# A change to a kernel

A Trainium2 kernel in raw Bass. Each change is traced through the code before it is run; then its result is given, and at the end why.

## The inputs

From the reference program:

~~~python
D_MODEL = 1024
BATCH = 1
SEQ = 512
DEPTH = 1
SSM_WIDTH = D_MODEL // 2
SSM_GROUP = 16
SSM_GROUPS = SSM_WIDTH // SSM_GROUP
SSM_STATE = 64
DT_MIN = 1e-3
DT_MAX = 1e-1
MLA_HEADS = 8
MLA_NOPE = 64
MLA_ROPE = 32
MLA_V = 64
MLA_Q_LORA = 384
MLA_KV_LORA = 256
ROPE_THETA = 10000.0
Q_BLOCK = 128
N_BRANCHES = 2
IN_SPLITS = [SSM_WIDTH,
             SSM_WIDTH + MLA_Q_LORA,
             SSM_WIDTH + MLA_Q_LORA + MLA_KV_LORA,
             SSM_WIDTH + MLA_Q_LORA + MLA_KV_LORA + MLA_ROPE]
IN_WIDTH = SSM_WIDTH + MLA_Q_LORA + MLA_KV_LORA + MLA_ROPE + N_BRANCHES * D_MODEL
MEM_TOKENS = 256
MEM_HEADS = 4
MEM_HEAD_DIM = D_MODEL // MEM_HEADS
PEER_HEADS = 8
PEER_N_KEYS = 128
PEER_EXPERTS = PEER_N_KEYS * PEER_N_KEYS
PEER_KEY_DIM = 256
PEER_HALF = PEER_KEY_DIM // 2
PEER_TOPK = 16
PEER_TOKEN_BLOCK = 128
NORM_EPS = 1e-6
kernel_name = "hybrid_s5_mla_peer_encoder"
~~~

The reference program's inputs, by name, type and shape:

~~~text
x: float32 [1, 512, 1024]
mem: float32 [1, 256, 1024]
positions: int32 [1, 512]
g_mix: float32 [1, 1024]
w_in: float32 [1, 1024, 3232]
b_gate: float32 [1, 2048]
ssm_lam_re: float32 [1, 2, 32, 64]
ssm_lam_im: float32 [1, 2, 32, 64]
ssm_log_dt: float32 [1, 2, 32]
ssm_b_re: float32 [1, 2, 32, 64, 16]
ssm_b_im: float32 [1, 2, 32, 64, 16]
ssm_c_re: float32 [1, 2, 32, 16, 64]
ssm_c_im: float32 [1, 2, 32, 16, 64]
ssm_d: float32 [1, 512]
w_ssm_glu: float32 [1, 512, 2048]
g_q_lora: float32 [1, 384]
w_uq: float32 [1, 384, 768]
g_kv_lora: float32 [1, 256]
w_ukv: float32 [1, 256, 1024]
w_mla_o: float32 [1, 512, 1024]
w_out: float32 [1, 1024, 1024]
g_mem_q: float32 [1, 1024]
g_mem_kv: float32 [1, 1024]
w_mem_q: float32 [1, 1024, 1024]
w_mem_kv: float32 [1, 1024, 2048]
w_mem_o: float32 [1, 1024, 1024]
g_peer: float32 [1, 1024]
w_peer_q: float32 [1, 1024, 2048]
peer_sub_keys: float32 [1, 8, 2, 128, 128]
peer_u: float32 [1, 16384, 1024]
peer_v: float32 [1, 16384, 1024]
g_final: float32 [1024]
~~~

## The kernel

This version passes the check below. Parts that the changes do not touch are left out, as marked.

~~~python
import math
from contextlib import ExitStack
import numpy as np
import concourse.bass as bass
import concourse.mybir as mybir
F32 = mybir.dt.float32
F32R = mybir.dt.float32r
I32 = mybir.dt.int32
U32 = mybir.dt.uint32
ALU = mybir.AluOpType
ACT = mybir.ActivationFunctionType
AX = mybir.AxisListType
P = 128
T, D = 512, 1024
NT, KD = T // P, D // P
# ... lines 16 to 25 left out
MT, MH, MD = 256, 4, 256
PH, NK, KH, TOPK = 8, 128, 128, 16
NHS = 2 * PH
NG = NT * PH
VEC = {}
# ... lines 31 to 33 left out
    VEC[_n] = (_at, _w)
    _at += _w
NVEC = _at
# ... lines 37 to 47 left out
SLAB = 2048
URING, VRING = 8, TOPK
# ... lines 50 to 64 left out
def psum_jobs():
# ... lines 66 to 82 left out
    for i in range(NH * NT + 3):
        h, qt = divmod(i, NT)
# ... lines 85 to 90 left out
        if i >= 3 and (i - 3) % NT == NT - 1:
            j.append(("O", (i - 3) // NT))
    for i in range(KD):
        j += [("gs", i), ("gm", i), ("val", i), ("gate", i), ("mla", i)]
# ... lines 95 to 110 stand in the diff
    u = []
    for i in range(KD):
        u += [(("gs", i), [("gs", i)], False), (("gm", i), [("gm", i)], False),
              (("glu", i), [("val", i), ("gate", i)], False), (("mla", i), [("mla", i)], False)]
    u += [(("out", n), [("out", n, 0), ("out", n, 1)], True) for n in range(4)]
# ... lines 116 to 122 stand in the diff
         (("c", 0), ("cq", 1)), (("c", 1), ("ckv", 0)), (("c", 2), ("kr",)),
         (("ukv",), ("K", NH - 2))]
    for i in range(KD):
        s.append((("gates", i), ("split", "gm", i)))
        s.append((("mix", i), ("split", "mla", i)))
    for kind in ("out", "mk", "mv"):
# ... lines 129 to 133 left out
def rows(w, lo, hi):
    return w[:, lo:hi].rearrange("(k p) n -> p k n", p=P)
def encoder_layer(nc, x, mem, positions, g_mix, w_in, b_gate, ssm_lam_re, ssm_lam_im, ssm_log_dt,
# ... lines 137 to 140 left out
    with ctx:
        def sb(name, *shape, dt=F32):
            return ctx.enter_context(nc.sbuf_tensor(name, list(shape), dt))
        def sem(name):
            return ctx.enter_context(nc.semaphore(name))
# ... lines 146 to 150 left out
        vec = sb("vec", P, NVEC)
        stat = sb("stat", P, 104)
        H = sb("H", P, NT, D)
# ... lines 154 to 157 left out
        XN, XNr = shared("XN", NT * D, "XNr")
        FTm, FTr = shared("FT", KD * T, "FTr")
        FT = FTm[:, :].rearrange("p (k t) -> p k t", k=KD)
        slabs = sb("slabs", P, SLOTS * SLAB)
        WS, WSr = shared("WS", 2 * SLAB, "WSr")
        R, Rr = shared("R", 28416, "Rr")
        xn = XN[:, :].rearrange("p (t d) -> p t d", t=NT)
        def reg(lo, *shape, base=R, parts=P):
            n = int(np.prod(shape))
            v = base[0:parts, lo:lo + n]
            names = "abcd"[:len(shape)]
            if len(shape) > 1:
                v = v.rearrange(f"p ({' '.join(names)}) -> p {' '.join(names)}",
                                **dict(zip(names, shape)))
            return v
# ... lines 173 to 217 left out
        mixtmp = [[reg(16384 + 512 * (5 * q + i), T) for i in range(5)] for q in range(2)]
        mixTs = [reg(12288, KD, T, base=Rr), reg(4608, KD, T, base=Rr)]
        memx = reg(0, 2, D)
        memTs = [reg(26368, KD, MT, base=Rr), reg(22528, KD, MT, base=Rr)]
# ... lines 222 to 233 stand in the diff
        gprow = reg(23040, D)
        gfrow = reg(24064, D)
        prod = reg(25088, D)
        sc1, cand1 = reg(26112, NK), reg(26368, TOPK * TOPK)
# ... lines 238 to 248 left out
        ex = reg(27632, TOPK)
        idx = [reg(27648 + TOPK * i, TOPK).bitcast(U32) for i in range(NT)]
        gate = [reg(27712 + TOPK * i, TOPK) for i in range(2)]
        wgt = [reg(27744 + TOPK * i, TOPK) for i in range(2)]
# ... lines 253 to 258 stand in the diff
        slab_in = [sem(f"slab_in{i}") for i in range(SLOTS)]
        ld_u = [sem(f"ld_u{i}") for i in range(URING)]
        ld_v = [sem(f"ld_v{i}") for i in range(VRING)]
# ... lines 262 to 268 stand in the diff
        args_done, trig_done, table_done = [sem(n) for n in ("args_done", "trig_done", "table_done")]
        vb_done, ext_done, w_done, s_done, yg_done, pow_done = [
            sem(n) for n in ("vb_done", "ext_done", "w_done", "s_done", "yg_done", "pow_done")]
        decay_set, scanned = sem("decay_set"), sem("scanned")
        lat_sq, lat_var, lat_std, lat_done = [sem(n) for n in ("lat_sq", "lat_var", "lat_std", "lat_done")]
        rope_arg, rope_sin, kr_done, qk_done = [sem(n) for n in ("rope_arg", "rope_sin", "kr_done", "qk_done")]
        negmax, p_done = sem("negmax"), sem("p_done")
        mix_done = sem("mix_done")
        x_hi, f_hi, f_lo = sem("x_hi"), sem("f_hi"), sem("f_lo")
        w_hi, w_lo = sem("w_hi"), sem("w_lo")
        mnegmax, mp_done = sem("mnegmax"), sem("mp_done")
        qw_in, q_filled, q_copied, s_filled, s_copied = [
            sem(n) for n in ("qw_in", "q_filled", "q_copied", "s_filled", "s_copied")]
        idx_ready, gates_neg, gates_exp = [sem(n) for n in ("idx_ready", "gates_neg", "gates_exp")]
# ... lines 283 to 288 stand in the diff
        uses = [sum(1 for i in range(len(jobs)) if i % 8 == b) for b in range(8)]
        def take(pe, key):
# ... lines 291 to 296 left out
        def await_full(eng, key):
            b, n = place[key]
            eng.wait_ge(filled[b], n + 1)
            return ps[b]
        def empty(key):
            return drained[place[key][0]]
        def await_drained(eng, key):
            b, n = place[key]
            eng.wait_ge(drained[b], n + 1)
        plan = slab_plan()
# ... lines 307 to 353 left out
        def await_slab(pe, key):
            n = slab_no[key]
            pe.wait_ge(slab_in[n % SLOTS], slab_need[n])
        units = split_units()
        unit_no = {k: i for i, (k, _, _) in enumerate(units)}
        def unit(key):
# ... lines 360 to 371 left out
            if whole:
                base, at, step = (FTr, WSr)[no % 2], 0, SLAB
            else:
                base, at, step = WSr, SLAB * (no % 2), SLAB // 2
# ... lines 376 to 391 left out
        qw = slab(("pq", 0), 8, 256)
# ... lines 393 to 397 left out
        def _(sp):
# ... lines 399 to 436 left out
            for k in range(3):
                src = w_uq[P * k:P * k + P, :].rearrange("p (h n) -> p h n", h=NH)
                sp.dma_start(wuq[:, k, :, 0:QD], src).then_inc(d_wuq, 16)
                sp.dma_start(wuq[:, k, :, QD:QD + 16], src[:, :, NOPE + 16:QD]).then_inc(d_wuq, 16)
                sp.dma_start(wuq[:, k, :, QD + 16:P], src[:, :, NOPE:NOPE + 16]).then_inc(d_wuq, 16)
            sp.dma_start(posb, positions[0].partition_broadcast(P)).then_inc(d_pos, 16)
            sp.dma_start(H[:, :, :], x[0].rearrange("(t p) d -> p t d", p=P)).then_inc(d_res, 16)
            for n in range(6, len(plan)):
                if plan[n][0] == ("mk", 0):
# ... lines 446 to 455 stand in the diff
            for t in range(NT):
                sp.wait_ge(final_done, t + 1)
                sp.dma_start(out[0, P * t:P * t + P, :], xn[:, t, :]).then_inc(d_out, 16)
# ... lines 459 to 465 stand in the diff
        def _(act):
            own = [0]
            def settle(ins):
                own[0] += 1
                ins.then_inc(c_act, 1)
                act.wait_ge(c_act, own[0])
            def copy_out(key, dst, src, scale=1.0):
                act.activation(dst, src, ACT.Copy, scale=scale).then_inc(empty(key), 1)
            def squares(part, src, scratch, kind=None):
                k, tiles = PARTS[part]
                for t in tiles:
                    if part == 0:
# ... lines 478 to 484 stand in the diff
                lo, hi = 16 * k + tiles[0], 16 * k + tiles[-1] + 1
                act.activation(stat[:, 8 + lo:8 + hi], stat[:, 4 + lo:4 + hi], ACT.Sqrt).then_inc(std_done, 1)
            def high(key, dst, src, scale=1.0):
                act.activation(dst, src, ACT.Copy, scale=scale).then_inc(x_hi, 1)
            def split(no):
                if no >= len(units):
                    return
                src, (hi, lo) = unit(units[no][0])
                await_slab(act, unit_slab(units[no][0]))
                await_place(act, no)
                act.activation(hi, src, ACT.Copy).then_inc(w_hi, 1)
# ... lines 496 to 557 left out
            def decays(q):
                if q:
                    act.wait_ge(scanned, q)
                for g in range(GB):
                    n = GB * q + g
                    ins = act.activation(M8[:, g, :], mask, ACT.Copy, scale=sm[:, 12, n:n + 1])
# ... lines 564 to 592 left out
            for q in range(G // 4):
                b = await_full(act, ("yt", q))
                for g in range(4):
                    ins = act.activation(ytok[:, :, 64 * q + 16 * g:64 * q + 16 * g + 16],
# ... lines 597 to 618 left out
            def exponentials(i, key, width, bufs, negs, scale, base, tkey):
                b = await_full(act, (key, i))
                act.wait_ge(negs, i + 1)
                if i >= 2:
                    await_full(act, (tkey, i - 2))
                act.activation(bufs[i % 2], b[:, 0:width], ACT.Exp, scale=scale,
                               bias=stat[:, base + i % 4:base + i % 4 + 1],
                               accum_out=stat[:, base + 4 + i % 4:base + 5 + i % 4]).then_inc(empty((key, i)), 1)
            head_in(0)
            for i in range(NH * NT + 3):
                if i < NH * NT:
                    exponentials(i, "S", T, Pm, negmax, QD ** -0.5, 80, "PT")
                if 2 <= i < NH * NT + 2:
                    h, qt = divmod(i - 2, NT)
# ... lines 633 to 653 left out
            for i in range(KD):
# ... lines 655 to 664 left out
                act.activation(s[0], b[:, :], ACT.Sigmoid).then_inc(empty(("gate", i)), 1)
                split(4 * i + 4)
                split(4 * i + 5)
            for n in range(2, 6):
                split(unit_no[("out", 0)] + n)
                if n == 3:
                    act.wait_ge(d_mem, 16)
# ... lines 672 to 678 stand in the diff
                split(unit_no[("mv", 0)] + n)
            split(unit_no[("mq", 0)])
            split(unit_no[("mq", 1)])
            for q in range(4):
# ... lines 683 to 725 stand in the diff
                act.activation(ex, cv, ACT.Exp, bias=nmx, accum_out=esum).then_inc(gates_exp, 1)
            def gelu_of(g):
                act.wait_ge(dots, (g + 1) * TOPK)
                act.activation(gel, act_row, ACT.Gelu_apprx_tanh).then_inc(gelu_done, 1)
            def diagonals(g, t, first=False, slots=range(TOPK)):
                act.wait_ge(w_ready, g + 1)
                for s in slots:
                    if not first or s >= DRING:
                        act.wait_ge(v_summed, g * TOPK + (s - DRING + 1))
                    act.activation(diag[s % DRING], ident, ACT.Copy,
                                   scale=wgt[t % 2][:, s:s + 1]).then_inc(diag_done, 1)
# ... lines 737 to 751 left out
                        gelu_of(g + 1)
# ... lines 753 to 762 stand in the diff
                head(h)
# ... lines 764 to 767 left out
        def _(dve):
            own = [0]
            def step(ins):
                own[0] += 1
                ins.then_inc(c_dve, 1)
                dve.wait_ge(c_dve, own[0])
# ... lines 774 to 779 left out
            def low(key, dst, src, hi, scale=None):
                highs[0] += 1
                dve.wait_ge(x_hi, highs[0])
                if scale is None:
                    ins = dve.tensor_tensor(dst, src, hi, ALU.subtract)
                else:
                    ins = dve.scalar_tensor_tensor(dst, src, scale, hi, ALU.mult, ALU.subtract)
                ins.then_inc(empty(key), 1)
            def low_features(name, key, parts, width):
                for k in range(KD):
                    b = await_full(dve, (key, k))
                    c = VEC[name][0] + k
                    low((key, k), parts[1][:, k, :], b[:, 0:width], parts[0][:, k, :], vec[:, c:c + 1])
            def split(no):
                if no >= len(units):
                    return
                src, (hi, lo) = unit(units[no][0])
                await_slab(dve, unit_slab(units[no][0]))
                await_place(dve, no)
                dve.wait_ge(w_hi, no + 1)
                dve.tensor_tensor(lo, src, hi, ALU.subtract).then_inc(w_lo, 1)
            def normalise(part, src, dst):
                k, tiles = PARTS[part]
                lo, hi = 16 * k + tiles[0], 16 * k + tiles[-1] + 1
                dve.wait_ge(sq_done, part + 1)
                dve.tensor_scalar(stat[:, 4 + lo:4 + hi], stat[:, lo:hi], 1.0 / D, EPS,
                                  ALU.mult, ALU.add).then_inc(var_done, 1)
                dve.wait_ge(std_done, part + 1)
                step(dve.reciprocal(stat[:, 12 + lo:12 + hi], stat[:, 8 + lo:8 + hi]))
                for t in tiles:
                    c = stat[:, 16 * k + 12 + t:16 * k + 13 + t]
                    dve.tensor_scalar(dst[:, t, :], src[:, t, :], c, None, ALU.mult).then_inc(xn_done, 1)
# ... lines 812 to 832 left out
            dve.tensor_copy(vec[:, :], b[:, 0:NVEC]).then_inc(empty(("vec",)), 1)
# ... lines 834 to 983 left out
            def turn(src, dsts):
                step(dve.tensor_tensor(tA[64:96, :], src[64:96, :], TAB[64:96, :], ALU.mult))
                step(dve.tensor_tensor(tB[64:96, :], src[96:128, :], TAB[96:128, :], ALU.mult))
                return [dve.tensor_tensor(d[64:96, :], tA[64:96, :], tB[64:96, :], ALU.add) for d in dsts]
# ... lines 988 to 1004 left out
            for i in range(NH * NT + 3):
# ... lines 1006 to 1009 left out
                if 2 <= i < NH * NT + 2:
                    h, qt = divmod(i - 2, NT)
# ... lines 1012 to 1033 left out
            for i in range(KD):
# ... lines 1035 to 1046 left out
                dve.tensor_tensor(s[4], b[:, :], s[2], ALU.mult).then_inc(empty(("mla", i)), 1)
                await_drained(dve, ("mla", i))
                tt(s[4], s[3], s[4], ALU.add)
# ... lines 1050 to 1078 stand in the diff
                split(unit_no[("mk", 0)] + n + 2)
            for n in range(4):
                b = await_full(dve, ("Vm", n))
                dve.tensor_copy(Vm[:, :, 256 * n:256 * n + 256],
# ... lines 1083 to 1091 stand in the diff
                    normal(i - 1, "Sm", Pmm, mp_done, 92)
                if 2 <= i < MH * NT + 2:
                    h, qt = divmod(i - 2, NT)
                    b = await_full(dve, ("PTm", i - 2))
                    if h >= 2:
                        await_full(dve, ("Om", h - 2, 1))
                    dve.tensor_copy(PTm[h % 2][:, :, P * qt:P * qt + P],
                                    b[:, 0:MT].rearrange("p (k q) -> p k q", k=2)).then_inc(empty(("PTm", i - 2)), 1)
                if i >= 3 and (i - 3) % NT == NT - 1:
# ... lines 1101 to 1109 stand in the diff
                ins.then_inc(c_loop, 1)
                dve.wait_ge(c_loop, count[0])
            def top16(vals, spare, v, ix):
                lstep(dve.max(v[:, 0:8], vals))
                lstep(dve.max_index(ix[:, 0:8], v[:, 0:8], vals))
                lstep(dve.match_replace(spare, v[:, 0:8], vals, NEG))
                lstep(dve.max(v[:, 8:16], spare))
                lstep(dve.max_index(ix[:, 8:16], v[:, 8:16], spare))
# ... lines 1118 to 1124 stand in the diff
            def topk(t):
                for s in range(2):
                    top16(SC[:, t, s, :], sc1, tv[:, s, :], ti[:, s, :])
                lstep(dve.tensor_copy(tif, ti))
# ... lines 1129 to 1141 left out
                lstep(dve.tensor_reduce(isel, eq, AX.X, ALU.add))
                lstep(dve.scalar_tensor_tensor(idx[t], isel[:, 0:16], float(NK), isel[:, 16:32], ALU.mult, ALU.add))
                dve.sem_inc(idx_ready, 1)
            def gates_of(g, t):
# ... lines 1146 to 1153 stand in the diff
                    dve.wait_ge(dots, g * TOPK + (s + 1))
            def weights(g, t):
                dve.wait_ge(gelu_done, g + 1)
                lstep(dve.tensor_tensor(wgt[t % 2], gel, gate[t % 2], ALU.mult))
                dve.sem_inc(w_ready, 1)
            def take_sum(g, t):
                dve.wait_ge(v_summed, (g + 1) * TOPK)
# ... lines 1161 to 1179 left out
            def final_variance(t):
                step(dve.tensor_tensor_reduce(prod, H[:, t, :], H[:, t, :], 1.0, 0.0, ALU.mult, ALU.add, sumsq(4, t)))
                dve.tensor_scalar(stat[:, 68 + t:69 + t], sumsq(4, t), 1.0 / D, EPS, ALU.mult, ALU.add).then_inc(var_done, 1)
            def final_rows(t):
                dve.wait_ge(std_done, len(PARTS) + t + 1)
# ... lines 1185 to 1202 stand in the diff
                head(h)
# ... lines 1204 to 1209 stand in the diff
            final_variance(NT - 1)
            for t in range(2, NT):
                final_rows(t)
        @block.tensor
        def _(pe):
            def turn(key, pieces):
                b = take(pe, key)
                for dst, src in pieces(b):
                    n = src.shape[0]
                    last = pe.transpose(dst, src, ident[0:n, 0:n])
                last.then_inc(full(key), 1)
            def product(key, groups, ready=None):
                b = take(pe, key)
                for m, (dst, terms) in enumerate(groups(b)):
                    for n, (lhs, rhs) in enumerate(terms):
                        if ready and m == 0 and n * KD % len(terms) == 0:
                            ready(n * KD // len(terms))
                        last = pe.matmul(dst, lhs, rhs, start=(n == 0), stop=(n == len(terms) - 1))
                last.then_inc(full(key), 1)
            def columns(t):
                return slice(P * t, P * t + P)
            def three(lhs, rhs):
                def terms(ks, by_tile=False):
                    pairs = ((0, 0), (1, 0), (0, 1))
                    order = [(k, q) for k in range(ks) for q in pairs] if by_tile else [(k, q) for q in pairs for k in range(ks)]
                    return [(lhs(a, k), rhs(b, k)) for k, (a, b) in order]
                return terms
# ... lines 1237 to 1334 left out
            for i in range(NH * NT + 3):
                h, qt = divmod(i, NT)
# ... lines 1337 to 1354 left out
            for i in range(KD):
# ... lines 1356 to 1362 left out
                pe.wait_ge(w_lo, unit_no[("glu", i)] + 1)
# ... lines 1364 to 1369 left out
                        await_drained(pe, ("O", h))
                pe.wait_ge(w_lo, unit_no[("mla", i)] + 1)
# ... lines 1372 to 1388 stand in the diff
            for n in range(4):
                pe.wait_ge(w_lo, unit_no[("mk", n)] + 1)
                w = unit(("mk", n))[1]
                product(("Km", n), lambda b: [
                    (b[:, 256 * m:256 * m + 256], three(lambda a, k: w[a][:, k, columns(m)],
                                                        lambda a, k: memTs[a][:, k, :])(KD, n == 0))
                    for m in range(2)], None if n else lambda k: await_drained(pe, ("mT", k)))
# ... lines 1396 to 1403 left out
            for q in range(4):
                turn(("keyT", q), lambda b: [(b[:, columns(i)], keyraw[:, 4 * q + i, :]) for i in range(4)])
# ... lines 1406 to 1425 stand in the diff
                    pe.wait_ge(mp_done, i - 1)
                    turn(("PTm", i - 2), lambda b: [(b[:, columns(k)], Pmm[i % 2][:, columns(k)]) for k in range(2)])
                if i >= 3 and (i - 3) % NT == NT - 1:
                    g = (i - 3) // NT
                    for n in range(NT):
                        await_drained(pe, ("PTm", NT * g + n))
# ... lines 1432 to 1460 stand in the diff
                ins.then_inc(q_filled, 1)
            def scores(h, s, first=False):
# ... lines 1463 to 1469 stand in the diff
            def group(g, t, taken=True):
                if taken:
                    pe.wait_ge(acc_taken, g - 1)
                for s in range(TOPK):
                    pe.wait_ge(ld_v[s], (g + 1) * 16)
                    pe.wait_ge(diag_done, g * TOPK + (s + 1))
# ... lines 1476 to 1496 left out
        def _(pool):
            own = [0]
            def step(ins):
                own[0] += 1
                ins.then_inc(c_pool, 1)
                pool.wait_ge(c_pool, own[0])
# ... lines 1503 to 1523 left out
            def square(dst, src):
                t0, t1 = sm[:, 13, :], sm[:, 95, :]
# ... lines 1526 to 1584 left out
            def u_row(g, t, s, first=False):
                if not first or s >= URING:
                    pool.wait_ge(dots, g * TOPK + (s - (URING - 1)))
                gather(Ub[s % URING], peer_u, idx[t], s, ld_u[s % URING])
# ... lines 1589 to 1592 left out
            def head(h, first=False, last=False):
                for t in range(NT):
# ... lines 1595 to 1598 left out
                    for s in range(TOPK):
                        if more:
# ... lines 1601 to 1615 stand in the diff
            head(PH - 1, last=True)
NAMES = ["x", "mem", "positions", "g_mix", "w_in", "b_gate", "ssm_lam_re", "ssm_lam_im", "ssm_log_dt",
# ... lines 1618 to 1636 left out
~~~

## The check

Each version is built for the chip and then run in the instruction-level simulator with its race detector on. The run must end, and the outputs must be finite and agree with the reference within bounds. A version can fail by a data race, a semaphore race, a deadlock, NaN or inf, wrong values, a read of memory that it has not written, or a refusal by the build. The simulator fills memory that was never written with NaN and refuses most reads of bytes that still belong to an earlier tile.

## Change 1, to the kernel above

~~~diff
--- before.py
+++ after.py
@@ -95,16 +95,26 @@
     j += [("out", n, p) for n in range(4) for p in range(2)]
     j += [("mT", k) for k in range(KD)] + [("Km", m) for m in range(4)]
     j += [("Vm", n) for n in range(4)] + [("keyT", q) for q in range(4)]
-    j += [("hT", k) for k in range(KD)] + [("Qm", m) for m in range(KD)]
-    for i in range(MH * NT + 3):
+    j += [("hT", k) for k in range(KD)]
+    def attend(i):
+        k = []
         if i < MH * NT:
-            j.append(("Sm", i))
+            k.append(("Sm", i))
         if 2 <= i < MH * NT + 2:
-            j.append(("PTm", i - 2))
+            k.append(("PTm", i - 2))
         if i >= 3 and (i - 3) % NT == NT - 1:
-            j += [("Om", (i - 3) // NT, d) for d in range(2)]
-    j += [("mo", n, p) for n in range(4) for p in range(2)]
-    j += [("p0", 0), ("p0", 1), ("q0", 0), ("q0", 1), ("s0",)]
+            k += [("Om", (i - 3) // NT, d) for d in range(2)]
+        return k
+    for m in range(KD):
+        j.append(("Qm", m))
+        if m >= 2:
+            j += attend(2 * m - 4) + attend(2 * m - 3)
+    for i in range(2 * KD - 4, MH * NT + 3):
+        j += attend(i)
+    j += [("mo", n) for n in range(4)]
+    j += [("late", 0, 2), ("p0", 0, 0), ("p0", 0, 1), ("late", 0, 3), ("q0", 0), ("s0", 0)]
+    j += [("p0", 1, 0), ("p0", 1, 1), ("late", 1, 2), ("q0", 1), ("s0", 1)]
+    j += [("late", 1, 3)] + [("late", n, t) for n in (2, 3) for t in (2, 3)]
     j += [("pT", k) for k in range(KD)]
     return j
 def split_units():
@@ -116,7 +126,7 @@
     u += [(("mk", n), [("Km", n)], True) for n in range(4)]
     u += [(("mv", n), [("Vm", n)], True) for n in range(4)]
     u += [(("mq", m), [("Qm", m)], False) for m in range(KD)]
-    u += [(("mo", n), [("mo", n, 0), ("mo", n, 1)], True) for n in range(4)]
+    u += [(("mo", n), [("mo", n)], True) for n in range(4)]
     return u
 def slab_plan():
     s = [(("u", 0), ("u", 3)), (("u", 1), ("u", 3)),
@@ -222,12 +232,15 @@
         KmT, Vm = reg(2048, KD, MT), reg(9728, 2, D)
         hTs = [FTs[1], reg(4608, KD, T, base=Rr)]
         QmT = reg(12288, KD, T)
-        OmTs = [reg(4608, KD, T, base=Rr), reg(24320, KD, T, base=Rr)]
+        OmTs = [reg(24320, KD, 2 * P, base=Rr), reg(26368, KD, 2 * P, base=Rr)]
+        OmF = reg(18944, KD, 2 * P)
+        late_w = [XN[:, 2048:4096].rearrange("p (k n) -> p k n", k=KD), reg(4608, KD, 256), reg(6656, KD, 256)]
         Pmm = [reg(16384, MT), reg(16640, MT)]
         PTm = [reg(16896, 2, T), reg(17920, 2, T)]
         keyraw = reg(18944, NHS, KH)
         keysT = reg(20992, NHS, NK)
         qhs = [reg(0, T), reg(512, T)]
+        qh2 = reg(0, 2, T)
         SC = reg(1024, NT, 2, NK)
         Vb = [reg(3072 + D * i, D) for i in range(VRING)]
         diag = [reg(19456 + P * i, P) for i in range(DRING)]
@@ -253,6 +266,7 @@
         act_row = reg(27776, TOPK)
         gel = reg(27792, TOPK)
         junk = reg(17408, D)
+        junk2 = reg(19456, D)
         ps = [ctx.enter_context(nc.psum_tensor(f"bank{i}", [P, 512], F32)) for i in range(8)]
         filled = [sem(f"filled{i}") for i in range(8)]
         drained = [sem(f"drained{i}") for i in range(8)]
@@ -262,7 +276,8 @@
         d_cst, d_vec, d_par, d_ssm = [sem(n) for n in ("d_cst", "d_vec", "d_par", "d_ssm")]
         d_x = [sem(f"d_x{t}") for t in range(NT)]
         d_res, d_wuq, d_pos, d_mem, d_key = [sem(n) for n in ("d_res", "d_wuq", "d_pos", "d_mem", "d_key")]
-        d_grow, d_out, d_within = sem("d_grow"), sem("d_out"), sem("d_within")
+        d_grow, d_frow, d_out, d_within = sem("d_grow"), sem("d_frow"), sem("d_out"), sem("d_within")
+        d_late = [sem(f"d_late{i}") for i in range(3)]
         c_dve, c_act, c_pool, c_loop = [sem(n) for n in ("c_dve", "c_act", "c_pool", "c_loop")]
         sq_done, var_done, std_done, xn_done = [sem(n) for n in ("sq_done", "var_done", "std_done", "xn_done")]
         ones_set, zeros_set, par_rows = [sem(n) for n in ("ones_set", "zeros_set", "par_rows")]
@@ -283,6 +298,7 @@
         dots, gelu_done, w_ready, diag_done, v_summed = [
             sem(n) for n in ("dots", "gelu_done", "w_ready", "diag_done", "v_summed")]
         acc_taken, final_done = sem("acc_taken"), sem("final_done")
+        xg_done = sem("xg_done")
         jobs = psum_jobs()
         place = {k: (i % 8, i // 8) for i, k in enumerate(jobs)}
         assert len(place) == len(jobs)
@@ -446,10 +462,20 @@
                     sp.wait_ge(mix_done, KD)
                     sp.dma_start(memx, mem[0].rearrange("(t p) d -> p t d", p=P)).then_inc(d_mem, 16)
                     sp.dma_start(keyraw, peer_sub_keys[0].rearrange("h s n d -> n (h s) d")).then_inc(d_key, 16)
+                if plan[n][0] == ("mo", 1):
+                    await_full(sp, ("Vm", 3))
+                    sp.dma_start(gprow, g_peer[0].partition_broadcast(P)).then_inc(d_grow, 16)
+                    await_full(sp, ("hT", KD - 1))
+                    sp.dma_start(late_w[0], rows(w_mem_o, 0, 256)).then_inc(d_late[0], 16)
                 load_slab(n)
-            await_full(sp, ("mo", 3, 1))
-            sp.dma_start(gprow, g_peer[0].partition_broadcast(P)).then_inc(d_grow, 16)
-            sp.dma_start(gfrow, g_final.partition_broadcast(P)).then_inc(d_grow, 16)
+                if plan[n][0] == ("mo", 3):
+                    await_full(sp, ("Qm", KD - 1))
+                    for i in range(1, 3):
+                        sp.dma_start(late_w[i], rows(w_mem_o, 256 * i, 256 * i + 256)).then_inc(d_late[i], 16)
+            await_full(sp, ("mo", 3))
+            sp.dma_start(gfrow, g_final.partition_broadcast(P)).then_inc(d_frow, 16)
+            await_full(sp, ("late", 0, 3))
+            sp.dma_start(late_w[0], rows(w_mem_o, 768, 1024)).then_inc(d_late[0], 16)
             for h in range(1, PH):
                 sp.wait_ge(q_filled, h * 2)
                 sp.dma_start(qw, rows(w_peer_q, h * 256, h * 256 + 256)).then_inc(qw_in, 16)
@@ -459,7 +485,7 @@
             sp.wait_ge(d_out, 16 * NT)
         NORMS = (NT, 2, NT, NT, NT)
         before = [sum(NORMS[:k]) for k in range(6)]
-        PARTS = [(0, (0, 1, 2, 3)), (1, (0, 1)), (2, (0, 1)), (2, (2, 3)), (3, (0,)), (3, (1, 2, 3))]
+        PARTS = [(0, (0, 1, 2, 3)), (1, (0, 1)), (2, (0, 1)), (2, (2, 3)), (3, (0,)), (3, (1,)), (3, (2, 3))]
         def sumsq(k, t):
             return stat[:, 16 * k + t:16 * k + t + 1]
         @block.scalar
@@ -478,7 +504,7 @@
                         act.wait_ge(d_x[t], 16)
                     if kind:
                         for n in range(4):
-                            await_drained(act, (kind, n, t // 2))
+                            await_drained(act, kind(n, t))
                     settle(act.activation(scratch, src[:, t, :], ACT.Square, accum_out=sumsq(k, t)))
                 act.sem_inc(sq_done, 1)
                 act.wait_ge(var_done, part + 1)
@@ -672,7 +698,7 @@
                     squares(1, memx, junk)
             features("g_mem_kv", "mT", memTs[0], MT, parts=True)
             for part in (2, 3):
-                squares(part, H, junk, "out")
+                squares(part, H, junk, lambda n, t: ("out", n, t // 2))
             for n in range(2, 4):
                 split(unit_no[("mk", 0)] + n)
             for n in range(4):
@@ -683,43 +709,57 @@
                 b = await_full(act, ("keyT", q))
                 copy_out(("keyT", q), keysT[:, 4 * q:4 * q + 4, :].rearrange("p k n -> p (k n)"), b[:, :])
             features("g_mem_q", "hT", hTs[0], T, parts=True)
+            def attend(i):
+                if i < MH * NT:
+                    exponentials(i, "Sm", MT, Pmm, mnegmax, MD ** -0.5, 92, "PTm")
+                if i in (12, 15):
+                    split(unit_no[("mo", i // 15)])
+                if i >= 3 and (i - 3) % NT == NT - 1:
+                    h = (i - 3) // NT
+                    for d in range(2):
+                        b = await_full(act, ("Om", h, d))
+                        act.activation(OmF[:, 2 * h + d, :], b[:, 256:512], ACT.Copy)
+                        high(("Om", h, d), OmTs[0][:, 2 * h + d, :], b[:, 0:256])
+            for q in range(4):
+                await_full(act, ("keyT", q))
             for m in range(KD):
                 b = await_full(act, ("Qm", m))
                 copy_out(("Qm", m), QmT[:, m, :], b[:, :])
                 if m + 2 < KD:
                     split(unit_no[("mq", m + 2)])
-            for i in range(MH * NT + 3):
-                if i < MH * NT:
-                    exponentials(i, "Sm", MT, Pmm, mnegmax, MD ** -0.5, 92, "PTm")
-                if i in (3, 7):
-                    split(unit_no[("mo", i // 4)])
-                if i >= 3 and (i - 3) % NT == NT - 1:
-                    h = (i - 3) // NT
-                    for d in range(2):
-                        b = await_full(act, ("Om", h, d))
-                        high(("Om", h, d), OmTs[0][:, 2 * h + d, :], b[:, :])
+                if m >= 2:
+                    attend(2 * m - 4)
+                    attend(2 * m - 3)
+            for i in range(2 * KD - 4, MH * NT + 3):
+                attend(i)
             split(unit_no[("mo", 2)])
             split(unit_no[("mo", 3)])
-            for part in (4, 5):
-                squares(part, H, junk, "mo")
-            for half in range(2):
-                b = await_full(act, ("p0", half))
+            def early_features(t):
+                b = await_full(act, ("p0", t, 0))
                 for n in range(4):
-                    c = VEC["g_peer"][0] + 4 * half + n
-                    ins = act.activation(FT[:, 4 * half + n, 0:P], b[:, P * n:P * n + P], ACT.Copy, scale=vec[:, c:c + 1])
-                ins.then_inc(empty(("p0", half)), 1)
-            for s in range(2):
-                b = await_full(act, ("q0", s))
-                copy_out(("q0", s), qhs[s][:, 0:P], b[:, 0:P])
-            for k in range(KD):
-                b = await_full(act, ("pT", k))
-                c = VEC["g_peer"][0] + k
-                copy_out(("pT", k), FT[:, k, P:T], b[:, P:T], scale=vec[:, c:c + 1])
+                    c = VEC["g_peer"][0] + n
+                    ins = act.activation(FT[:, n, P * t:P * t + P], b[:, P * n:P * n + P], ACT.Copy, scale=vec[:, c:c + 1])
+                ins.then_inc(empty(("p0", t, 0)), 1)
+            def early_query(t):
+                b = await_full(act, ("q0", t))
+                copy_out(("q0", t), qh2[:, :, P * t:P * t + P], b[:, 0:2 * P].rearrange("p (s n) -> p s n", s=2))
+            squares(4, H, junk, lambda n, t: ("mo", n))
+            squares(5, H, junk, lambda n, t: ("mo", n))
+            early_features(0)
+            early_query(0)
+            early_features(1)
+            early_query(1)
+            def later_features():
+                squares(6, H, junk2, lambda n, t: ("late", n, t))
+                for k in range(KD):
+                    b = await_full(act, ("pT", k))
+                    c = VEC["g_peer"][0] + k
+                    copy_out(("pT", k), FT[:, k, 2 * P:T], b[:, 2 * P:T], scale=vec[:, c:c + 1])
             def queries_out(h, s, first=False):
                 act.wait_ge(q_filled, h * 2 + (s + 1))
                 if not first:
                     act.wait_ge(s_filled, h * 2 + (s - 1))
-                cols = slice(P if first else 0, T)
+                cols = slice(2 * P if first else 0, T)
                 act.activation(qhs[s][:, cols], ps[4 + s][:, cols], ACT.Copy).then_inc(q_copied, 1)
             def gate_exponentials(g):
                 act.wait_ge(gates_neg, g + 1)
@@ -753,10 +793,11 @@
             def final_root(t):
                 act.wait_ge(var_done, len(PARTS) + t + 1)
                 act.activation(stat[:, 72 + t:73 + t], stat[:, 68 + t:69 + t], ACT.Sqrt).then_inc(std_done, 1)
+            gate_exponentials(0)
+            gate_exponentials(1)
+            later_features()
             queries_out(0, 0, True)
             queries_out(0, 1, True)
-            gate_exponentials(0)
-            gate_exponentials(1)
             gelu_of(0)
             head(0, first=True)
             for h in range(1, PH - 1):
@@ -1050,29 +1091,23 @@
                 step(dve.tensor_copy(mixTs[0][:, i, :], s[4]))
                 dve.tensor_tensor(mixTs[1][:, i, :], s[4], mixTs[0][:, i, :], ALU.subtract).then_inc(mix_done, 1)
                 split(4 * i + 5)
-            def residual(kind, part):
+            def mixed_in():
                 for n in range(4):
                     for p in range(2):
-                        b = await_full(dve, (kind, n, p))
+                        b = await_full(dve, ("out", n, p))
                         h = H[:, 2 * p:2 * p + 2, 256 * n:256 * n + 256]
                         dve.tensor_tensor(h, b[:, :].rearrange("p (t n) -> p t n", t=2), h,
-                                          ALU.add).then_inc(empty((kind, n, p)), 1)
-                    if kind == "out":
-                        split(unit_no[("out", 0)] + n + 2)
-                        if n == 1:
-                            normalise(1, memx, memx)
-                    elif n < 2:
-                        if n == 0:
-                            dve.wait_ge(w_lo, unit_no[("mo", 2)])
-                        split(unit_no[("mo", 2)] + n)
-                if kind == "out":
-                    low_features("g_mem_kv", "mT", memTs, MT)
+                                          ALU.add).then_inc(empty(("out", n, p)), 1)
+                    split(unit_no[("out", 0)] + n + 2)
+                    if n == 1:
+                        normalise(1, memx, memx)
+                low_features("g_mem_kv", "mT", memTs, MT)
                 for p in range(2):
                     for n in range(4):
-                        await_drained(dve, (kind, n, p))
-                    normalise(part + p, H, xn)
+                        await_drained(dve, ("out", n, p))
+                    normalise(2 + p, H, xn)
             dve.wait_ge(d_res, 16)
-            residual("out", 2)
+            mixed_in()
             for n in range(4):
                 b = await_full(dve, ("Km", n))
                 dve.tensor_copy(KmT[:, 2 * n:2 * n + 2, :].rearrange("p m t -> p (m t)"), b[:, :]).then_inc(empty(("Km", n)), 1)
@@ -1083,9 +1118,7 @@
                                 b[:, :].rearrange("p (t n) -> p t n", t=2)).then_inc(empty(("Vm", n)), 1)
                 split(unit_no[("mv", 0)] + n + 2)
             low_features("g_mem_q", "hT", hTs, T)
-            for m in range(2, KD):
-                split(unit_no[("mq", m)])
-            for i in range(MH * NT + 3):
+            def attend(i):
                 if i < MH * NT:
                     row_max(i, "Sm", MT, mnegmax, MD ** -0.5, 92)
                 if 1 <= i <= MH * NT:
@@ -1101,9 +1134,44 @@
                     h = (i - 3) // NT
                     for d in range(2):
                         b = await_full(dve, ("Om", h, d))
-                        low(("Om", h, d), OmTs[1][:, 2 * h + d, :], b[:, :], OmTs[0][:, 2 * h + d, :])
-            residual("mo", 4)
-            dve.wait_ge(d_grow, 32)
+                        low(("Om", h, d), OmTs[1][:, 2 * h + d, :], b[:, 0:256], OmTs[0][:, 2 * h + d, :])
+            for m in range(KD):
+                if m + 2 < KD:
+                    split(unit_no[("mq", m + 2)])
+                if m >= 2:
+                    attend(2 * m - 4)
+                    attend(2 * m - 3)
+            for i in range(2 * KD - 4, MH * NT + 3):
+                attend(i)
+            for n in range(4):
+                b = await_full(dve, ("mo", n))
+                h = H[:, 0:2, 256 * n:256 * n + 256]
+                dve.tensor_tensor(h, b[:, :].rearrange("p (t n) -> p t n", t=2), h,
+                                  ALU.add).then_inc(empty(("mo", n)), 1)
+                if n < 2:
+                    if n == 0:
+                        dve.wait_ge(w_lo, unit_no[("mo", 2)])
+                    split(unit_no[("mo", 2)] + n)
+            for n in range(4):
+                await_drained(dve, ("mo", n))
+            normalise(4, H, xn)
+            normalise(5, H, xn)
+            def early_features(t):
+                b = await_full(dve, ("p0", t, 1))
+                for n in range(4):
+                    c = VEC["g_peer"][0] + 4 + n
+                    ins = dve.tensor_scalar(FT[:, 4 + n, P * t:P * t + P], b[:, P * n:P * n + P], vec[:, c:c + 1], None, ALU.mult)
+                ins.then_inc(empty(("p0", t, 1)), 1)
+            def gained(t):
+                dve.tensor_tensor(xn[:, t, :], xn[:, t, :], gprow, ALU.mult).then_inc(xg_done, 1)
+            def later(*pieces):
+                for n, t in pieces:
+                    b = await_full(dve, ("late", n, t))
+                    h = H[:, t, 256 * n:256 * n + 256]
+                    dve.tensor_tensor(h, b[:, 0:256], h, ALU.add).then_inc(empty(("late", n, t)), 1)
+            early_features(0)
+            dve.wait_ge(d_grow, 16)
+            gained(0)
             count = [0]
             def lstep(ins):
                 count[0] += 1
@@ -1118,7 +1186,7 @@
             def scores(h, first=False):
                 for s in range(2):
                     dve.wait_ge(s_filled, h * 2 + (s + 1))
-                    t0 = 1 if first else 0
+                    t0 = 2 if first else 0
                     lstep(dve.tensor_copy(SC[:, t0:, s, :],
                                           ps[6 + s][:, P * t0:].rearrange("p (t n) -> p t n", n=NK)))
                 dve.sem_inc(s_copied, 1)
@@ -1146,8 +1214,8 @@
                 dve.wait_ge(gates_exp, g + 1)
                 lstep(dve.reciprocal(rinv, esum))
                 lstep(dve.tensor_scalar(gate[t % 2], ex, rinv, None, ALU.mult))
-            def dot_products(g, t):
-                for s in range(TOPK):
+            def dot_products(g, t, slots=range(TOPK)):
+                for s in slots:
                     dve.wait_ge(ld_u[s % URING], (g * 2 + (s // URING + 1)) * 16)
                     dve.tensor_tensor_reduce(prod, Ub[s % URING], xn[:, t, :], 1.0, 0.0, ALU.mult, ALU.add,
                                              act_row[:, s:s + 1]).then_inc(dots, 1)
@@ -1185,18 +1253,34 @@
                 c = stat[:, 76 + t:77 + t]
                 step(dve.reciprocal(c, stat[:, 72 + t:73 + t]))
                 dve.scalar_tensor_tensor(xn[:, t, :], H[:, t, :], c, gfrow, ALU.mult, ALU.mult).then_inc(final_done, 1)
-            b = await_full(dve, ("s0",))
-            lstep(dve.tensor_copy(SC[:, 0, :, :], b[:, 0:2 * NK].rearrange("p (s n) -> p s n", s=2)))
-            dve.sem_inc(empty(("s0",)), 1)
+            def early_scores(t):
+                b = await_full(dve, ("s0", t))
+                lstep(dve.tensor_copy(SC[:, t, :, :], b[:, 0:2 * NK].rearrange("p (s n) -> p s n", s=2)))
+                dve.sem_inc(empty(("s0", t)), 1)
+            early_scores(0)
             topk(0)
+            early_features(1)
+            gained(1)
+            later((0, 2), (0, 3), (1, 2))
+            gates_of(0, 0)
+            early_scores(1)
+            later((1, 3))
+            topk(1)
+            later((2, 2), (2, 3))
+            gates_of(1, 1)
+            dve.wait_ge(xg_done, 1)
+            dot_products(0, 0, range(URING))
+            later((3, 2), (3, 3))
+            for n in range(4):
+                for t in (2, 3):
+                    await_drained(dve, ("late", n, t))
+            normalise(6, H, xn)
+            dot_products(0, 0, range(URING, TOPK))
             await_full(dve, ("pT", KD - 1))
-            for t in range(NT):
-                step(dve.tensor_tensor(xn[:, t, :], xn[:, t, :], gprow, ALU.mult))
-            gates_of(0, 0)
+            gained(2)
+            gained(3)
             scores(0, first=True)
-            topk(1)
-            gates_of(1, 1)
-            dot_products(0, 0)
+            dve.wait_ge(xg_done, NT)
             weights(0, 0)
             head(0, first=True)
             for h in range(1, PH - 1):
@@ -1204,6 +1288,7 @@
             head(PH - 1, last=True)
             for t in range(NT - 1):
                 final_variance(t)
+            dve.wait_ge(d_frow, 16)
             for t in range(2):
                 final_rows(t)
             take_sum(NG - 1, NT - 1)
@@ -1372,17 +1457,17 @@
                 w = unit(("mla", i))[1]
                 product(("mla", i), lambda b: [(b[:, :], three(lambda a, k: w[a][:, k, :],
                                                                lambda a, k: OTs[a][:, k, :])(4))])
-            def token_major(kind, src, ready):
-                for n in range(4):
-                    pe.wait_ge(w_lo, unit_no[(kind, n)] + 1)
-                    w = unit((kind, n))[1]
-                    for p in range(2):
-                        first = (n, p) == (0, 0)
-                        product((kind, n, p), lambda b: [
-                            (b[:, 256 * t:256 * t + 256],
-                             three(lambda a, k: src[a][:, k, columns(2 * p + t)], lambda a, k: w[a][:, k, :])(KD, first))
-                            for t in range(2)], ready if first else None)
-            token_major("out", mixTs, lambda k: pe.wait_ge(mix_done, k + 1))
+            def out_ready(k):
+                pe.wait_ge(mix_done, k + 1)
+            for n in range(4):
+                pe.wait_ge(w_lo, unit_no[("out", n)] + 1)
+                w = unit(("out", n))[1]
+                for p in range(2):
+                    first = (n, p) == (0, 0)
+                    product(("out", n, p), lambda b: [
+                        (b[:, 256 * t:256 * t + 256],
+                         three(lambda a, k: mixTs[a][:, k, columns(2 * p + t)], lambda a, k: w[a][:, k, :])(KD, first))
+                        for t in range(2)], out_ready if first else None)
             pe.wait_ge(xn_done, before[2])
             for k in range(KD):
                 turn(("mT", k), lambda b: [(b[:, columns(t)], memx[:, t, columns(k)]) for t in range(2)])
@@ -1406,20 +1491,18 @@
             pe.wait_ge(xn_done, before[3])
             for k in range(KD):
                 turn(("hT", k), lambda b: [(b[:, columns(t)], xn[:, t, columns(k)]) for t in range(NT)])
-            for m in range(KD):
+            def memory_query(m):
                 pe.wait_ge(w_lo, unit_no[("mq", m)] + 1)
                 w = unit(("mq", m))[1]
                 product(("Qm", m), lambda b: [(b[:, :], three(lambda a, k: w[a][:, k, :],
                                                               lambda a, k: hTs[a][:, k, :])(KD, m == 0))],
                         None if m else lambda k: await_drained(pe, ("hT", k)))
-            for m in range(KD):
-                await_drained(pe, ("Qm", m))
-            for n in range(4):
-                await_drained(pe, ("Km", n))
-                await_drained(pe, ("Vm", n))
-            for i in range(MH * NT + 3):
+            def attend(i):
                 h, qt = divmod(i, NT)
                 if i < MH * NT:
+                    if qt == 0:
+                        await_drained(pe, ("Qm", 2 * h))
+                        await_drained(pe, ("Qm", 2 * h + 1))
                     product(("Sm", i), lambda b: [
                         (b[:, 0:MT], [(QmT[:, 2 * h + d, columns(qt)], KmT[:, 2 * h + d, :]) for d in range(2)])])
                 if 2 <= i < MH * NT + 2:
@@ -1432,29 +1515,61 @@
                     for d in range(2):
                         product(("Om", g, d), lambda b: [
                             (b[:, :], [(Vm[:, k, columns(2 * g + d)], PTm[g % 2][:, k, :]) for k in range(2)])])
-            token_major("mo", OmTs, lambda k: await_drained(pe, ("Om", k // 2, k % 2)))
-            pe.wait_ge(xn_done, before[3] + 1)
-            for half in range(2):
-                turn(("p0", half), lambda b: [(b[:, columns(n)], xn[:, 0, columns(4 * half + n)]) for n in range(4)])
-            await_slab(pe, ("pq", 0))
-            for s in range(2):
-                product(("q0", s), lambda b: [
-                    (b[:, 0:P], [(qw[:, k, columns(s)], FT[:, k, 0:P]) for k in range(KD)])],
-                        None if s else lambda k: await_drained(pe, ("p0", k // 4)))
+            for n in range(4):
+                await_drained(pe, ("Km", n))
+                await_drained(pe, ("Vm", n))
+            for m in range(KD):
+                memory_query(m)
+                if m >= 2:
+                    attend(2 * m - 4)
+                    attend(2 * m - 3)
+            for i in range(2 * KD - 4, MH * NT + 3):
+                attend(i)
+            for n in range(4):
+                pe.wait_ge(w_lo, unit_no[("mo", n)] + 1)
+                w = unit(("mo", n))[1]
+                product(("mo", n), lambda b: [
+                    (b[:, 256 * t:256 * t + 256],
+                     three(lambda a, k: OmTs[a][:, k, columns(t)], lambda a, k: w[a][:, k, :])(KD, n == 0))
+                    for t in range(2)], None if n else lambda k: await_drained(pe, ("Om", k // 2, k % 2)))
+            def late(n, t):
+                pe.wait_ge(d_late[n % 3], 16 * (n // 3 + 1))
+                product(("late", n, t), lambda b: [
+                    (b[:, 0:256], [(OmF[:, k, columns(t - 2)], late_w[n % 3][:, k, :]) for k in range(KD)])])
+            def early_turns(t):
+                pe.wait_ge(xn_done, before[3] + 1 + t)
+                for half in range(2):
+                    turn(("p0", t, half), lambda b: [(b[:, columns(n)], xn[:, t, columns(4 * half + n)]) for n in range(4)])
+            def early_query(t):
+                product(("q0", t), lambda b: [
+                    (b[:, columns(s)], [(qw[:, k, columns(s)], FT[:, k, columns(t)]) for k in range(KD)])
+                    for s in range(2)], lambda k: await_drained(pe, ("p0", t, k // 4)))
+                await_drained(pe, ("q0", t))
+                product(("s0", t), lambda b: [
+                    (b[:, columns(s)], [(qhs[s][:, columns(t)], keysT[:, s, :])]) for s in range(2)])
             for q in range(4):
                 await_drained(pe, ("keyT", q))
-            for s in range(2):
-                await_drained(pe, ("q0", s))
-            product(("s0",), lambda b: [(b[:, columns(s)], [(qhs[s][:, 0:P], keysT[:, s, :])]) for s in range(2)])
+            await_slab(pe, ("pq", 0))
+            late(0, 2)
+            early_turns(0)
+            late(0, 3)
+            early_query(0)
+            early_turns(1)
+            late(1, 2)
+            early_query(1)
+            late(1, 3)
+            for n in (2, 3):
+                for t in (2, 3):
+                    late(n, t)
             pe.wait_ge(xn_done, before[4])
             for k in range(KD):
-                turn(("pT", k), lambda b: [(b[:, columns(t)], xn[:, t, columns(k)]) for t in range(1, NT)])
+                turn(("pT", k), lambda b: [(b[:, columns(t)], xn[:, t, columns(k)]) for t in (2, 3)])
             for k in range(KD):
                 await_drained(pe, ("pT", k))
             def queries(h, s, first=False):
                 if s == 0 and not first:
                     pe.wait_ge(qw_in, h * 16)
-                cols = slice(P if first else 0, T)
+                cols = slice(2 * P if first else 0, T)
                 for k in range(KD):
                     ins = pe.matmul(ps[4 + s][:, cols], qw[:, k, columns(s)], FT[:, k, cols],
                                     start=(k == 0), stop=(k == KD - 1))
@@ -1463,7 +1578,7 @@
                 pe.wait_ge(q_copied, h * 2 + (s + 1))
                 if not first:
                     pe.wait_ge(s_copied, h)
-                for t in range(1 if first else 0, NT):
+                for t in range(2 if first else 0, NT):
                     keys = keysT[:, h * 2 + s, :]
                     ins = pe.matmul(ps[6 + s][:, columns(t)], qhs[s][:, columns(t)], keys, start=True, stop=True)
                 ins.then_inc(s_filled, 1)
@@ -1601,15 +1716,13 @@
                             u_row(g + 1, (t + 1) % NT, s)
                         if not first or t:
                             v_row(g, t, s)
-            await_drained(pool, ("pT", KD - 1))
-            await_full(pool, ("mo", 3, 1))
+            await_full(pool, ("mo", 3))
             pool.wait_ge(idx_ready, 1)
-            for s in range(URING):
+            for s in range(TOPK):
                 u_row(0, 0, s, first=True)
+            await_full(pool, ("late", 3, 3))
             for s in range(VRING):
                 v_row(0, 0, s, first=True)
-            for s in range(URING, TOPK):
-                u_row(0, 0, s, first=True)
             head(0, first=True)
             for h in range(1, PH - 1):
                 head(h)
~~~

### Trace

1. Hunks in order.
- psum_jobs: Qm interleaved with attend; ("mo", n) loses its part; new jobs late, p0/q0/s0 per tile. The PE order must match it.
- split_units: mo feeds one job.
- Buffers in R: OmTs 24320–26368 and 26368–28416, OmF 18944–20992, late_w in XN 2048–4096 and R 4608–6656, 6656–8704, qh2 0–1024.
- junk2 at R 19456–20480.
- Semaphores d_frow, d_late[3], xg_done.
- sync: the gprow load moves, the gfrow load gets d_frow, and late_w loads are added. PARTS splits into 7.
- scalar: attend interleaved, OmF copies, early and later features, squares(6) with junk2.
- vector: attend interleaved, later(), gained(), dot_products in slot ranges.
- tensor: memory_query, attend, mo over tiles 0–1, late over tiles 2–3, early turns and queries.
- pool: u rows first, then V rows after late(3,3) is full.

2. Does the PE issue in job order, and can a bank wait close a cycle? Number late(0,2) as 0. Then p0(0,0) is 1, p0(0,1) 2, late(0,3) 3, q0(0) 4, s0(0) 5, p0(1,·) 6 and 7, late(1,2) 8, q0(1) 9, s0(1) 10, late(1,3) 11, late(2,2) 12, late(2,3) 13, late(3,2) 14, late(3,3) 15, then pT from 16. The PE calls run in that order. Job 8 needs job 0 drained; the vector engine does that in `later((0, 2), (0, 3), (1, 2))` after early_features(1), which needs only job 7. Job 11 needs job 3, drained by the same call. Jobs 12 to 15 need 4 to 7, drained by early code. Job 16 needs job 8, and jobs 22 and 23 need 14 and 15, drained before normalise(6). No cycle here.

3. Attention interleave. At m = 2 the PE does Qm(2), Sm(0), Sm(1); h = 0 waits on Qm 0 and 1, already issued. At m = 4, i = 4 needs Qm 2 and 3. At m = 7, i = 10 and 11 need Qm 4 and 5. Then i = 12 needs 6 and 7. The vector engine runs `split(unit_no[("mq", m + 2)])` before attend at each m, so Qm(4) gets its low part after split at m = 2, which waits only for the scalar engine's matching split. The order holds on all three engines.

4. OmF against keyraw, the same columns 18944–20992. The scalar engine waits `await_full(act, ("keyT", q))` for all q before attend, so the PE's reads of keyraw are over. OmF's readers wait on Om drained through mo(0)'s ready; the OmF copy precedes high() on the scalar queue, which raises x_hi, which low() awaits before draining. Closed.

5. late_w. Slot 0 covers xn tiles 2 and 3; its load waits for hT(7) full, the last PE read of those tiles. Its reload waits for late(0,3) full and late(3,·) waits `16 * (3 // 3 + 1)` = 32. Slots 1 and 2 overlap hTs[1] (4608–8704) and load after Qm(7) full. normalise(6) rewrites tiles 2 and 3 only after the vector engine has drained all late jobs. Closed.

6. gprow 23040–24064 overlaps memTs[1] 22528–24576; the load waits for Vm(3) full, after the Km and Vm products. gfrow 24064–25088 overlaps OmTs[0] from 24320; it waits for mo(3) full. The top-16 scratch lies over OmTs too, but follows s0, later on the PE than mo. Closed.

7. xn gains. gained(0) follows await_full p0(0,1), after both turns of tile 0. `dve.wait_ge(xg_done, 1)` stands before dot_products. gained(2) and gained(3) follow pT(7) full. The later dot products, head included, come after a wait of xg_done at NT = 4, except slots 8–15 of group 0, which use tile 0 only. Closed.

8. U ring. u_row s = 8 waits dots 1, s = 15 waits dots 8; the vector engine does slots 0–7 first without needing V rows. V rows then wait for late(3,3) full, so Vb up to 19456 does not meet OmF's readers or PTm. Ub's placement is in lines left out.

9. Norm counts. before[3] = 10, before[4] = 14; normalise(4), (5) and (6) give 1, 1 and 2, so early turns wait 11 and 12 and pT waits 14. Final roots use len(PARTS) = 7. These agree.

10. junk for parts 4 and 5 is 17408–18432, over PTm; these squares wait for mo drained on every n, after Om. Closed.

11. junk2 is 19456–20480; OmF is 18944 + 256k, so k = 2 to 5 lie exactly in junk2. Who still reads OmF when squares(6) writes? The code is `squares(6, H, junk2, lambda n, t: ("late", n, t))`. For each t in (2, 3) the loop waits `await_drained(act, kind(n, t))` over n, then does Square into scratch. At t = 2 the waits name late(0..3, 2) only. The PE runs late(3,2), then late(3,3), whose operands are `OmF[:, k, columns(t - 2)]`, with columns 128–256 of each k: for k = 2, R 19584–19712, inside junk2.

12. Does anything else order late(3,3) before that write? late(3,2) and late(3,3) are jobs 14 and 15, in adjacent banks, and the drained count of late(3,2) says nothing of late(3,3). The scalar engine's earlier waits are gate_exponentials(0) and (1); gates_of(1,1) sits on the vector queue before `later((3, 2), (3, 3))`. The vector engine's add for (3,2) waits only late(3,2) full and then raises its drained semaphore. The preceding dot products wait on ld_u, fed by Pool u rows issued before Pool's wait on late(3,3). `gelu_of` and queries come afterwards. So no chain of semaphores leads from late(3,3)'s reads to the first Square. At t = 3 the wait does cover late(3,3), too late for the first write.

13. Would engine order help? The Trainium skill's big-picture page says engines are independent and meet only through semaphores, so unsynchronised access to the same memory is a hazard. The PE's in-order completion places late(3,3) after late(3,2), the wrong direction. The usual timing may let late(3,3) finish during the dot products, but that is no ordering.

14. Remaining: diag also starts at 19456, but its writer is the scalar engine after later_features. qh2 rows 0–1024 and SC 1024–2048 lie on memx, long dead. No other fault shows.

15. The one fault is the scalar engine's Square of tile 2 into junk2 against the PE reading OmF for late(3,3), unordered. Values would probably survive in time order, yet a race detector that follows semaphores should report it. No earlier failure was found, so the forecast is a data race in SBUF.

Verdict before the run: it fails with a data race (chance of passing: 10 in 100).

### Result

The version failed with a data race.

~~~text
RaceCondition: Single-core race (core 0)
WRITE(R) without proper synchronization with prior op READ(R) which is PE instruction #2921, but this WRITE is only synchronized with PE instructions through #2918.
Prior Instruction I-11500 :  PE Matmult out=[dt.float32@bank7_set:[[512, 128], [1, 256]]] in=[dt.float32@XN_set+2560:[[4096, 128], [1, 256]], dt.float32@R_set+19584:[[28416, 128], [1, 128]]] start_tensor_calc=False stop_tensor_calc=False tile_size=(128, 128) tile_position=(0, 0) 
Current Instruction I-1272 : ACT Activation wait:S[drained6]>=40 out=[dt.float32@R_set+19456:[[28416, 128], [1, 1024]], dt.float32@stat_set+50:[[104, 128], [1, 1]]] in=[dt.float32@H_set+2048:[[4096, 128], [1, 1024]], 0, 1, 0] func=ActivationFunctionType.Square  update:S[c_act]++1
~~~

## Trying a fix

Steps 11 and 12 found this. Bank7's `R_set+19584` is `OmF[:, 2, columns(1)]`, read by PE #2921 in late(3,3); the ACT Square writes `R_set+19456`, `junk2`, synchronised only through #2918 by `drained6`. A wait for late(3,3) must precede the first Square.

~~~diff
--- before.py
+++ after.py
@@ -751,4 +751,5 @@
             early_query(1)
             def later_features():
+                await_full(act, ("late", 3, 3))
                 squares(6, H, junk2, lambda n, t: ("late", n, t))
                 for k in range(KD):
~~~

Late(3,3) is the PE's last reader of `OmF`, and its full count follows the earlier matmuls, so both Squares come after every read. The wait adds no count or space. It closes no cycle: late(3,3) needs job 7 drained and the second `d_late[0]` load, and neither waits for `squares(6)`. The Square of tile 3 already needed that product drained. The remaining risk is a second race hidden behind this one, likely around left-out placements such as `Ub`. Chance of passing: 82 in 100.

The patched version passed the check.

The run confirms that `await_full(act, ("late", 3, 3))` closes the reported race and that no second fault stops the check; the patched version was not run on a chip. It is a cure: the order it adds is the one that the shared bytes need. It gives up only the overlap of tile 2's Square with late(3,3). The forecast's remark on `Ub` rested on left-out lines, and the pass shows no fault there.

## Why change 1 failed

The deciding rule, from the message, is that a write must be synchronised with the prior reads of its bytes; the Trainium skill's overview calls unsynchronised access a real hazard. Before the change the squares went into `junk`, over `PTm`, whose readers had finished, so drains of the tile's own products were enough. On a chip the squares could enter tile 3's product and corrupt `H`.

The trace in hindsight. The forecast was right, and by the reported cause. Steps 11 and 12 decided it, and both hold. The result settles step 12's search for another ordering chain: the checker saw none. Step 3's "waits only" is too narrow: the vector engine's `split` also runs `await_slab` and `await_place` before it waits on `w_hi`; the patched version's pass shows no fault in that order. Step 8 left the placement of `Ub` to left-out lines; the patched version's pass gives no sign of a fault there. Steps 13 and 15 guessed that timing would usually hide the overlap; no run shows that.

To carry over. When scratch is placed over an operand that several products read, check that the first write is ordered after every earlier read of those bytes, not only after the products whose results the writer needs.
